# Stores of the hidden parts to DRAM moved from the sync queue to a GpSimd loop, with the sync engine's MLP weight prefetch simplified

A Trainium2 kernel in raw Bass, reviewed for correctness before it was run.

## The reference

~~~python
import jax, jax.numpy as jnp
from jax import lax
import numpy as np
D_MODEL = 1024
BATCH = 1
SEQ = 1024
DEPTH = 1
CTX_LEN = 256
GRID_W = 64
D_MIX = D_MODEL
GLA_WIDTH = D_MIX // 2
CONV_WIDTH = D_MIX // 4
POOL_WIDTH = D_MIX - GLA_WIDTH - CONV_WIDTH
GLA_HEADS = 4
GLA_DV = GLA_WIDTH // GLA_HEADS
GLA_DK = GLA_DV // 2
GLA_KEY_WIDTH = GLA_HEADS * GLA_DK
GATE_RANK = 16
GATE_TAU = 16.0
CHUNK = 64
CONV_K = 3
CONV_HEADS = 4
POOL_WINDOWS = (2, 4, 8, 16)
POOL_GROUP = POOL_WIDTH // len(POOL_WINDOWS)
D_FF = 4 * D_MODEL
N_MOD = 6
EPS = 1e-6
Q_OFF = 0
K_OFF = Q_OFF + GLA_KEY_WIDTH
V_OFF = K_OFF + GLA_KEY_WIDTH
G_OFF = V_OFF + GLA_WIDTH
R_OFF = G_OFF + 2 * GATE_RANK
CB_OFF = R_OFF + GLA_WIDTH
CC_OFF = CB_OFF + CONV_WIDTH
CH_OFF = CC_OFF + CONV_WIDTH
P_OFF = CH_OFF + CONV_WIDTH
IN_COLS = P_OFF + POOL_WIDTH
kernel_name = 'hybrid_gla_conv_pool_dit_trunk'
def rmsnorm(x, w):
    xf = x.astype(jnp.float32)
    y = xf * lax.rsqrt(jnp.mean(xf * xf, axis=-1, keepdims=True) + EPS)
    return (y * w.astype(jnp.float32)).astype(x.dtype)
def modulate(x, w, shift, scale):
    return rmsnorm(x, w) * (1 + scale) + shift
def adaln(cvec, w_mod, b_mod, n):
    m = jax.nn.silu(cvec) @ w_mod[:, : n * D_MODEL] + b_mod[: n * D_MODEL]
    return jnp.split(m, n, axis=-1)
def to_heads(t, h):
    b, n, w = t.shape
    return t.reshape(b, n, h, w // h).transpose(0, 2, 1, 3)
def rev(t):
    return jnp.flip(t, axis=2)
def gla_kvg(k_raw, v_raw, z_raw, gate_w, gate_b):
    k = to_heads(k_raw, GLA_HEADS).astype(jnp.float32)
    v = to_heads(v_raw, GLA_HEADS).astype(jnp.float32)
    gates = tuple(
        to_heads(jax.nn.log_sigmoid((z_raw[..., d * GATE_RANK:(d + 1) * GATE_RANK] @ gate_w[d]
                                     + gate_b[d]).astype(jnp.float32)) / GATE_TAU, GLA_HEADS)
        for d in range(2))
    return k, v, gates
def gla_chunked(q, k, v, g, s0):
    bsz, h, n, _ = q.shape
    nc = n // CHUNK
    ch = lambda t: t.reshape(bsz, h, nc, CHUNK, t.shape[-1])
    q, k, v, g = ch(q), ch(k), ch(v), ch(g)
    b = jnp.cumsum(g, axis=3)
    b_last = b[:, :, :, -1:, :]
    u = jnp.einsum('bhncd,bhnce->bhnde', k * jnp.exp(b_last - b), v)
    decay = jnp.exp(b_last[:, :, :, 0, :])
    def step(s, inp):
        u_n, a_n = inp
        return a_n[..., None] * s + u_n, s
    s_final, s_before = lax.scan(step, s0, (jnp.moveaxis(u, 2, 0), jnp.moveaxis(decay, 2, 0)))
    s_before = jnp.moveaxis(s_before, 0, 2)
    qe = q * jnp.exp(b)
    ki = k * jnp.exp(-b)
    tri = jnp.tril(jnp.ones((CHUNK, CHUNK), dtype=bool))
    a = jnp.where(tri, jnp.einsum('bhntd,bhnsd->bhnts', qe, ki), 0.0)
    o = jnp.einsum('bhnts,bhnse->bhnte', a, v) + jnp.einsum('bhntd,bhnde->bhnte', qe, s_before)
    return o.reshape(bsz, h, n, -1), s_final
def gla_final_state(k, v, g):
    gc = jnp.cumsum(g, axis=2)
    return jnp.einsum('bhnd,bhne->bhde', k * jnp.exp(gc[:, :, -1:, :] - gc), v)
def gla_bidir(q, k, v, gates, s_init):
    o_f, s_f = gla_chunked(q, k, v, gates[0], s_init[0])
    o_b, s_b = gla_chunked(rev(q), rev(k), rev(v), rev(gates[1]), s_init[1])
    return o_f + rev(o_b), (s_f, s_b)
def gla_out(o, r, norm_w):
    o = o * lax.rsqrt(jnp.mean(o * o, axis=-1, keepdims=True) + EPS) * norm_w.astype(jnp.float32)
    bsz, h, n, dv = o.shape
    o = o.transpose(0, 2, 1, 3).reshape(bsz, n, h * dv)
    return (o * jax.nn.silu(r.astype(jnp.float32))).astype(r.dtype)
def short_conv(bg, cg, hv, conv_w):
    z = cg * hv
    length = z.shape[-2]
    zp = jnp.pad(z, [(0, 0)] * (z.ndim - 2) + [(CONV_K // 2, CONV_K // 2), (0, 0)])
    y = sum(conv_w[j] * zp[..., j:j + length, :] for j in range(CONV_K))
    return bg * y
def multi_scale_pool(u, pool_w, pool_scale):
    length = u.shape[-2]
    uf = u.astype(jnp.float32)
    cs = jnp.concatenate([jnp.zeros_like(uf[..., :1, :]), jnp.cumsum(uf, axis=-2)], axis=-2)
    t = np.arange(length)
    outs = []
    for gi, w in enumerate(POOL_WINDOWS):
        lo = np.clip(t - w // 2, 0, length)
        hi = np.clip(t + w // 2, 0, length)
        sl = slice(gi * POOL_GROUP, (gi + 1) * POOL_GROUP)
        csg = cs[..., sl]
        mean = (jnp.take(csg, hi, axis=-2) - jnp.take(csg, lo, axis=-2)) / (hi - lo).astype(np.float32)[:, None]
        outs.append(mean - uf[..., sl])
    p = jnp.stack(outs, axis=-2)
    y = jnp.einsum('...lgc,gcd->...lgd', p, pool_w.astype(jnp.float32))
    y = y.reshape(y.shape[:-2] + (POOL_WIDTH,)) * pool_scale.astype(jnp.float32)
    return y.astype(u.dtype)
def mix_and_mlp(x, proj, o_gla, n_seg, g1, sh2, sc2, g2, norm2_w, gla_norm_w, conv_w, pool_w,
                pool_scale, w_out, w_mlp1, w_mlp2):
    bsz, n, _ = proj.shape
    seg = lambda t: t.reshape(bsz, n_seg, n // n_seg, t.shape[-1])
    y_gla = gla_out(o_gla, proj[..., R_OFF:CB_OFF], gla_norm_w)
    y_conv = short_conv(seg(proj[..., CB_OFF:CC_OFF]), seg(proj[..., CC_OFF:CH_OFF]),
                        seg(proj[..., CH_OFF:P_OFF]), conv_w).reshape(bsz, n, CONV_WIDTH)
    y_pool = multi_scale_pool(seg(proj[..., P_OFF:IN_COLS]), pool_w, pool_scale).reshape(bsz, n, POOL_WIDTH)
    mix = jnp.concatenate([y_gla, y_conv, y_pool], axis=-1) @ w_out
    x = x + g1 * mix
    h2 = modulate(x, norm2_w, sh2, sc2)
    return x + g2 * (jnp.square(jax.nn.relu(h2 @ w_mlp1)) @ w_mlp2)
def setup_inputs(seed: int = 0) -> dict:
    key = jax.random.key(seed)
    ks = jax.random.split(key, 20)
    f32 = jnp.float32
    nrm = lambda k, shape, s: jax.random.normal(k, shape, f32) * s
    return {
        'x': nrm(ks[0], (BATCH, SEQ, D_MODEL), 1.0),
        'c': nrm(ks[1], (BATCH, D_MODEL), 1.0),
        'ctx': nrm(ks[2], (BATCH, CTX_LEN, D_MODEL), 1.0),
        'c_ctx': nrm(ks[3], (D_MODEL,), 1.0),
        'w_mod': nrm(ks[4], (DEPTH, D_MODEL, N_MOD * D_MODEL), 0.5 * D_MODEL ** -0.5),
        'b_mod': nrm(ks[5], (DEPTH, N_MOD * D_MODEL), 0.02),
        'norm1_w': 1.0 + nrm(ks[6], (DEPTH, D_MODEL), 0.02),
        'norm2_w': 1.0 + nrm(ks[7], (DEPTH, D_MODEL), 0.02),
        'w_in': nrm(ks[8], (DEPTH, D_MODEL, IN_COLS), D_MODEL ** -0.5),
        'gla_gate_w': nrm(ks[9], (DEPTH, 2, GATE_RANK, GLA_KEY_WIDTH), GATE_RANK ** -0.5),
        'gla_gate_b': jax.random.uniform(ks[10], (DEPTH, 2, GLA_KEY_WIDTH), f32, 1.0, 5.0),
        'gla_norm_w': 1.0 + nrm(ks[11], (DEPTH, GLA_DV), 0.02),
        'conv_w': nrm(ks[12], (DEPTH, CONV_K, CONV_WIDTH), CONV_K ** -0.5),
        'pool_w': nrm(ks[13], (DEPTH, len(POOL_WINDOWS), POOL_GROUP, POOL_GROUP), POOL_GROUP ** -0.5),
        'pool_scale': 1.0 + nrm(ks[14], (DEPTH, POOL_WIDTH), 0.02),
        'w_out': nrm(ks[15], (DEPTH, D_MIX, D_MODEL), D_MIX ** -0.5),
        'w_mlp1': nrm(ks[16], (DEPTH, D_MODEL, D_FF), D_MODEL ** -0.5),
        'w_mlp2': nrm(ks[17], (DEPTH, D_FF, D_MODEL), D_FF ** -0.5),
        'final_norm_w': 1.0 + nrm(ks[18], (D_MODEL,), 0.02),
    }
def reference(x, c, ctx, c_ctx, w_mod, b_mod, norm1_w, norm2_w, w_in, gla_gate_w, gla_gate_b,
              gla_norm_w, conv_w, pool_w, pool_scale, w_out, w_mlp1, w_mlp2, final_norm_w):
    bsz, n, _ = x.shape
    rows = n // GRID_W
    xc = ctx
    for l in range(DEPTH):
        last = l == DEPTH - 1
        sh1, sc1, g1, sh2, sc2, g2 = [m[:, None, :] for m in adaln(c, w_mod[l], b_mod[l], N_MOD)]
        h = modulate(x, norm1_w[l], sh1, sc1)
        proj = h @ w_in[l]
        q = to_heads(proj[..., Q_OFF:K_OFF], GLA_HEADS).astype(jnp.float32) * GLA_DK ** -0.5
        k, v, gates = gla_kvg(proj[..., K_OFF:V_OFF], proj[..., V_OFF:G_OFF], proj[..., G_OFF:R_OFF],
                              gla_gate_w[l], gla_gate_b[l])
        if last:
            csh1, csc1 = adaln(c_ctx, w_mod[l], b_mod[l], 2)
            hc = modulate(xc, norm1_w[l], csh1, csc1)
            pc = hc @ w_in[l][:, K_OFF:R_OFF]
            kc, vc, gc = gla_kvg(pc[..., :V_OFF - K_OFF], pc[..., V_OFF - K_OFF:G_OFF - K_OFF],
                                 pc[..., G_OFF - K_OFF:], gla_gate_w[l], gla_gate_b[l])
            s_ctx = (gla_final_state(kc, vc, gc[0]), gla_final_state(rev(kc), rev(vc), rev(gc[1])))
        else:
            csh1, csc1, cg1, csh2, csc2, cg2 = adaln(c_ctx, w_mod[l], b_mod[l], N_MOD)
            hc = modulate(xc, norm1_w[l], csh1, csc1)
            pc = hc @ w_in[l]
            qc = to_heads(pc[..., Q_OFF:K_OFF], GLA_HEADS).astype(jnp.float32) * GLA_DK ** -0.5
            kc, vc, gc = gla_kvg(pc[..., K_OFF:V_OFF], pc[..., V_OFF:G_OFF], pc[..., G_OFF:R_OFF],
                                 gla_gate_w[l], gla_gate_b[l])
            s0 = jnp.zeros((bsz, GLA_HEADS, GLA_DK, GLA_DV), jnp.float32)
            oc, s_ctx = gla_bidir(qc, kc, vc, gc, (s0, s0))
            xc = mix_and_mlp(xc, pc, oc, 1, cg1, csh2, csc2, cg2, norm2_w[l], gla_norm_w[l], conv_w[l],
                             pool_w[l], pool_scale[l], w_out[l], w_mlp1[l], w_mlp2[l])
        o_lat, _ = gla_bidir(q, k, v, gates, s_ctx)
        x = mix_and_mlp(x, proj, o_lat, rows, g1, sh2, sc2, g2, norm2_w[l], gla_norm_w[l], conv_w[l],
                        pool_w[l], pool_scale[l], w_out[l], w_mlp1[l], w_mlp2[l])
    return rmsnorm(x, final_norm_w)
_drawn_inputs = setup_inputs
def setup_inputs(seed=0):
    import zlib
    import numpy as np
    out = dict(_drawn_inputs(seed))
    spreads = {}
    factors = {'norm1_w': 6.302,
     'norm2_w': 41.263,
     'gla_gate_w': 2.749,
     'gla_norm_w': 64.0,
     'pool_scale': 64.0,
     'final_norm_w': 8.427,
     'ctx': 5.58,
     'c_ctx': 8.0,
     'gla_gate_b': 3.481}
    for name, (base, spread) in spreads.items():
        noise = np.random.default_rng([zlib.crc32(name.encode()), seed]).standard_normal(out[name].shape)
        drawn = base * np.exp(spread * noise) if base else spread * noise
        out[name] = __import__('jax').numpy.asarray(drawn.astype(out[name].dtype))
    for name, factor in factors.items():
        out[name] = (out[name] * factor).astype(out[name].dtype)
    return out
~~~

## The kernel before

This version passed the check below.

Parts that the change does not touch are left out, as marked.

~~~python
from contextlib import ExitStack
import concourse.bass as bass
from concourse import mybir
F32 = mybir.dt.float32
F32R = mybir.dt.float32r
U8 = mybir.dt.uint8
U32 = mybir.dt.uint32
ALU = mybir.AluOpType
ACT = mybir.ActivationFunctionType
P = 128
D = 1024
KT = D // P
N = 1024
NC = 256
NA = N + NC
HALF = 512
HEADS, DK, DV = 4, 64, 128
CH = 64
NCH = N // CH
TT = N // P
SEG = 64
NSEG = N // SEG
PADW = SEG + 16
WINDOWS = (2, 4, 8, 16)
RANK = 16
TAU = 16.0
EPS = 1e-6
NFC = 4
CK = D
KIB = 1024
LINE = 256
PROJ = ["V0", "V1", "V2", "V3", "K0", "K1", "Q0", "Q1", "P0", "P1", "CC0", "CH0", "CB0",
        "R0", "R1", "CC1", "CH1", "R2", "R3", "CB1"]
NPROJ = len(PROJ)
MAIN = ["G", "V0", "g0", "V1", "g1", "V2", "g2", "V3", "g3"] + PROJ[4:]
M_OF = {name: m for m, name in enumerate(MAIN)}
M_OUT = len(MAIN)
M_MLP = M_OUT + KT
T_OUT = NPROJ
T_MLP = T_OUT + KT
NSTREAM = T_MLP + 2 * NFC * KT
LO_H2 = KT
LO_HID = LO_H2 + 2 * KT
NCK = 2 * NFC
NPART = 7
ACC_A, ACC_C, ACC_B = range(3)
PARTS = ((ACC_A, 0, 0, True), (ACC_C, 1, 1, True), (ACC_A, 0, 1, False), (ACC_C, 0, 1, False),
         (ACC_A, 1, 1, False), (ACC_B, 0, 0, True), (ACC_A, 1, 0, False))
ADDS_TO = {2: 0, 3: 1, 4: 2, 6: 4}
READ_BEFORE = {3: 2, 4: 1, 5: 0}
NPROD = 2 * NPART
NMP = 16
KP = KT // 2
HID_ORDER = (0, 5, 2, 1, 4, 3, 6)
HID_AT = {j: n for n, j in enumerate(HID_ORDER)}
T_ORDER = (0, 3, 4, 1, 2, 5, 6)
T_AT = {j: n for n, j in enumerate(T_ORDER)}
LAST_AT = {j: n for n, j in enumerate((0, 3, 1, 2, 5, 4, 6))}
LAST_LO_AT = {j: n for n, j in enumerate((0, 1, 3, 2, 5, 4, 6))}
def t_at(pair):
    return LAST_AT if isinstance(pair, int) and pair == NMP - 1 else T_AT
PLAIN = (0, 5, 2, 1)
SUMS = (2, 1, 4, 6)
PLAN = {}
# ... lines 65 to 81 left out
HEAD_AT = (9 * 8 + 3, 11 * 8 + 4, 13 * 8 + 5, 15 * 8)
OUT_AT = (10 * 8, 12 * 8, 14 * 8 + 1, 15 * 8 + 4)
UPD_AT = (0, 0, 11 * 8, 12 * 8 + 6)
CHAIN_AT = (7 * 8 + 1, 8 * 8 + 1, 11 * 8 + 5, 13 * 8 + 2)
MIX_AT = (9 * 8, 11 * 8 + 6, 13 * 8 + 2, 14 * 8 + 1)
BACK_AT = (8, 11, 12, 13)
# ... lines 88 to 103 left out
MODS_EARLY, MODS_LATE = (0, 2), (1, 3)
IN_GATES = ((0, 1), (2, 3), (4, 5), (6, 7))
MOD_SLOT = {34 + 4 * _i: KT + _i for _i in range(KT)}
NLATE = 2 * KT
for _g, _q in enumerate((36, 68)):
    put(_q // 8, _q % 8, "md", _g)
for _jobs in PLAN.values():
    _jobs.sort(key=lambda job: (job[0] != "O"))
MIX_ORDER = [0, 1, 6, 7, 4, 2, 3, 5]
GROUPS = 4
ROWS = 32 * GROUPS
FILL = (10, 2)
LOW_AT = 3
H_ORDER = (4, 5, 6, 7, 0, 1, 2, 3)
OUT_DVE = (6, 6)
OUT_POOL = tuple(KT - _n for _n in OUT_DVE)
OUT_ORDER = ((0, 1, 2, 6, 3, 7, 4, 5), (0, 1, 2, 3, 6, 4, 7, 5))
BANKED = ("vt", "kt", "kc", "cs", "u", "A", "ns", "pl", "md")
SMALL = [(_name, _j) for _j in range(KT) for _name in ("rows", "turn")]
# ... lines 123 to 125 left out
S_OF = {job: s for s, job in enumerate(SMALL)}
COLS = {}
# ... lines 128 to 133 left out
NSMALL = _at
NFIRST = COLS["inv"][0]
def hybrid_trunk(nc, wstream, wg_in, wm1, wm2, xt, ct, small_in, gw_in, out):
    ctx = ExitStack()
    with ctx:
# ... lines 139 to 150 left out
        HA = area(64 * KIB)
# ... lines 152 to 158 left out
        SMALL_AT = area(NSMALL * 4)
# ... lines 160 to 171 left out
        STATE = area(4 * P * 4)
        state = at("state", [P, HEADS, DV], F32, STATE)
        wg_parts = at("wg_parts", [P, KT, 4 * RANK], F32R, STATE)
        PM = area(NSEG * PADW)
        pmask = at("pmask", [P, NSEG, PADW], U8, PM)
        wg = at("wg", [P, KT, 32], F32, PM)
        EARLY = area(4 * KIB)
# ... lines 179 to 186 left out
        ZB = area(16 * KIB)
        ZC = area(16 * KIB)
        ZA = area(16 * KIB)
        ZD = area(8 * KIB)
        ZE = area(16 * KIB)
        ZT = area(16 * KIB)
        ZF = cursor[0]
# ... lines 194 to 232 left out
        X = at("X", [P, KT, N], F32, ZB)
        h_hi = [at("h_hi0", [P, KT, HALF], F32R, ZA + 16 * KIB), at("h_hi1", [P, KT, HALF], F32R, HA)]
        h_lo = [at("h_lo0", [P, KT, HALF], F32R, ZB), at("h_lo1", [P, KT, HALF], F32R, HA + 16 * KIB)]
        SUM_AT = {1: HA + 32 * KIB, 2: HA + 48 * KIB, 4: ZA, 6: ZB + 16 * KIB}
        h_sum = {j: at(f"h_sum{j}", [P, 2, KP, HALF], F32R, SUM_AT[j]) for j in SUMS}
        h_raw = {j: at(f"h_raw{j}", [P, KP, HALF], F32, SUM_AT[j] + 8 * KIB) for j in SUMS}
        ZG = ZA + 64 * KIB
# ... lines 240 to 248 left out
        LATE = ZB - 12 * KIB
# ... lines 250 to 252 left out
        W_AT = {0: LATE, 5: LATE + 4 * KIB, 1: LATE + 8 * KIB, 2: ZA + 32 * KIB, 3: ZA + 36 * KIB, 4: ZA + 48 * KIB,
# ... lines 254 to 256 left out
        STAGE_AT = {0: w_hi_at, 3: HA, 5: HA + 4 * KIB, 1: HA + 16 * KIB, 2: HA + 20 * KIB, 4: ZA + 40 * KIB, 6: ZA + 44 * KIB}
        stage = [at(f"stage{n}", [P, 2, HALF], F32R, STAGE_AT[n]) for n in range(NPART)]
        T_EVEN = ((ZA, ZA + 4 * KIB), (ZA + 8 * KIB, ZA + 12 * KIB), (HA + 8 * KIB, HA + 12 * KIB),
                  (HA + 24 * KIB, HA + 28 * KIB), (ZB + 16 * KIB, ZB + 20 * KIB), (ZB + 24 * KIB, ZB + 28 * KIB),
                  (w_lo_at, w_lo_at + 4 * KIB))
        T_LAST = {0: HA + 48 * KIB, 3: HA + 52 * KIB, 1: HA + 56 * KIB, 5: HA + 60 * KIB, 2: HA + 32 * KIB,
                  4: HA + 36 * KIB, 6: HA + 40 * KIB}
        stage_last = [at(f"stage_last{n}", [P, 2, HALF], F32R, T_LAST[n]) for n in range(NPART)]
        t_even = [[at(f"t_even{n}_{b}", [P, 2, HALF], F32R, T_EVEN[n][b]) for b in range(2)] for n in range(NPART)]
        tset = [t_even, [[stage[n], stage_last[n]] for n in range(NPART)]]
        XR_AT = {0: ZA + 16 * KIB, 1: ZA + 20 * KIB, 2: ZB, 3: ZB + 4 * KIB, 4: ZA + 24 * KIB, 5: ZA + 28 * KIB,
                 6: ZB + 8 * KIB, 7: ZB + 12 * KIB}
        XR = [at(f"XR{m}", [P, N], F32, XR_AT[m]) for m in range(KT)]
        RAW_AT = (ZA + 56 * KIB, raw_at)
# ... lines 271 to 273 left out
        hidden_kept = nc.dram_tensor("hidden_kept", (NMP, NPART, P, 2 * HALF), F32, kind="Internal")
        x_kept = nc.dram_tensor("x_kept", (KT, P, N), F32, kind="Internal")
        main = ctx.enter_context(nc.psum_tensor("main", [P, 2, N], F32))
        ob = ctx.enter_context(nc.psum_tensor("ob", [P, N], F32))
        sm = ctx.enter_context(nc.psum_tensor("sm", [P, 2, HALF], F32))
        def sem(name):
            return ctx.enter_context(nc.semaphore(name))
# ... lines 281 to 383 left out
        t_hi = sem("t_hi")
        t_lo = sem("t_lo")
        t_stored = [sem(f"t_stored{n}") for n in range(NPART)]
        t_loaded = [sem(f"t_loaded{n}") for n in range(NPART)]
        prod_done = sem("prod_done")
# ... lines 389 to 429 left out
        def mix_block(k):
            if k < 4:
                return y_gla(k), by_tile
            return (yconv[:, k - 4, :] if k < 6 else ypool[:, k - 6, :]), (lambda ap: ap)
        def mix_parts(k):
            n = MIX_ORDER.index(k)
# ... lines 436 to 468 left out
        def sources(odd):
            return (hid_block(odd, 0, 0), t_tmp[:, 0, :], t_tmp[:, 1, :], hid_block(odd, 1, 1), hid_block(odd, 0, 1),
                    hid_block(odd, 1, 0), t_tmp[:, 0, :])
        def stream1(pair):
            return T_MLP + 16 * (pair // 4) + 2 * (pair % 4)
        block = ctx.enter_context(nc.Block())
        @block.sync
        def _(sp):
# ... lines 477 to 484 left out
                sp.dma_start(raw[:, t % 2, :, :].rearrange("p k c -> p (k c)"), wstream[t]).then_inc(raw_loaded[t % 2], 16)
            def load_mod(n):
                if n >= 2:
                    sp.wait_ge(mod_taken, n - 1)
                sp.dma_start(mbuf[:, n % 2, :], wm2[MODS_EARLY[n // KT], n % KT]).then_inc(mbuf_loaded[n % 2], 16)
            sp.dma_start(xs[:, :, N:NA], ct).then_inc(ctx_loaded, 16)
            for k in range(KT):
                sp.dma_start(xs[:, k, 0:N], xt[k]).then_inc(x_wmod_loaded[k], 16)
            load_wmod(0)
            sp.dma_start(wg[:, :, :].rearrange("p k c -> p (k c)"), wg_in).then_inc(wg_loaded, 16)
            load_wmod(1)
            load_tile(0)
            for j in range(2, KT):
                load_wmod(j)
            sp.dma_start(gw[:, :, :].rearrange("r h c -> r (h c)"), gw_in).then_inc(gw_loaded, 16)
            sp.dma_start(small[:, NFIRST:NSMALL], small_in[:, NFIRST:NSMALL]).then_inc(masks_loaded, 16)
            for t in range(1, 4):
                load_tile(t)
            sp.wait_ge(h1_lo, 2 * KT)
            slot = {n: KT * (j + 1) + 1 for j, part in enumerate(IN_GATES) for n in part}
            slot.update({n: q for q, n in MOD_SLOT.items()})
            loads = [(slot[max(n - 2, 0)], 0, load_mod, n) for n in range(2 * KT)]
            loads += [(KT * (t - 3) + 3, 1, load_tile, t) for t in range(4, T_OUT + 2)]
            for _, _, load, n in sorted(loads, key=lambda x: (x[0], x[1], x[3])):
                load(n)
            sp.wait_ge(o_done, 2 * HEADS)
            sp.dma_start(X[:, 0:4, :], xt[0:4].rearrange("k p n -> p k n")).then_inc(x2_loaded[0], 16)
            load_tile(T_OUT + 2)
            def load_late(i):
                if i >= 4:
                    sp.wait_ge(late_taken, i - 3)
                sp.dma_start(mbuf_late[:, i % 4, :], wm2[MODS_LATE[i % 2], i // 2]).then_inc(late_loaded[i % 4], 16)
            sp.wait_ge(lo_made, KT)
            for i in range(4):
                load_late(i)
            load_tile(T_OUT + 3)
            sp.dma_start(X[:, 4:8, :], xt[4:8].rearrange("k p n -> p k n")).then_inc(x2_loaded[1], 16)
            for i in range(4, 6):
                load_late(i)
            load_tile(T_OUT + 4)
            for i in range(6, 10):
                load_late(i)
            def keep_x(n, first, last):
                for m in range(first, last):
                    if m < KT - 2:
                        sp.wait_ge(main_free[1 - m % 2], m // 2 + ((M_OUT + m % 2) // 2 + 1))
                    else:
                        sp.wait_ge(res_half, m - (KT - 2) + 1)
                        sp.wait_ge(main_free[1 - m % 2], (M_OUT + m) // 2 + 1)
                sp.dma_start(x_kept[first:last].rearrange("k p n -> p k n"), X[:, first:last, :]).then_inc(x_stored[n], 16)
            def load_w1(pair, b, stream):
                for row in range(2):
                    sp.dma_start(raw1[b][:, row, :, :].rearrange("p k c -> p (k c)"),
                                 wstream[bass.ds(stream + row, 1)].rearrange("a p c -> p (a c)")).then_inc(w1_loaded[b], 16)
            def load_w2(s, stream, odd):
                sp.dma_start(raw2[s][:, :, :], wstream[bass.ds(stream, 4)][:, :, odd * HALF:(odd + 1) * HALF]
                             .rearrange("m p c -> p m c")).then_inc(w2_loaded[s], 16)
            def keep_hidden(pair, j):
                sp.wait_ge(t_lo, pair * NPART + (T_AT[j] + 1))
                sp.dma_start(hidden_kept[bass.ds(pair, 1), j].rearrange("a p c -> p (a c)"),
                             stage[j][:, :, :].rearrange("p x n -> p (x n)").bitcast(F32)).then_inc(t_stored[j], 16)
            def load_hidden(c, odd, j, b):
                sp.dma_start(tset[odd][j][b][:, :, :].rearrange("p x n -> p (x n)").bitcast(F32),
                             hidden_kept[bass.ds(c * 2 + b, 1), j].rearrange("a p c -> p (a c)")).then_inc(t_loaded[j], 16)
            def load_x(m):
                sp.dma_start(XR[m][:, :], x_kept[m]).then_inc(x_back[m // 4], 16)
            for t in range(T_OUT + 5, T_MLP + 2):
                load_tile(t)
                for i in range(2 * (t - T_OUT), min(2 * (t - T_OUT) + 2, NLATE)):
                    load_late(i)
                if t == T_OUT + 6:
                    keep_x(0, 0, 4)
            keep_x(1, 4, 6)
            sp.wait_ge(split_done, T_MLP + 1)
            sp.dma_start(raw1[1][:, 0, :, :].rearrange("p k c -> p (k c)"), wstream[stream1(1)]).then_inc(w1_loaded[1], 16)
            keep_x(2, 6, 8)
            sp.wait_ge(split_done, T_MLP + 2)
            sp.dma_start(raw1[1][:, 1, :, :].rearrange("p k c -> p (k c)"), wstream[stream1(1) + 1]).then_inc(w1_loaded[1], 16)
            sp.wait_ge(sum_made, 1 + 3 * KP)
            load_w1(2, 0, stream1(2))
            sp.wait_ge(plain_lo, 4)
            load_w1(3, 1, stream1(3))
            def load_next(i, load):
                sp.wait_ge(w1_lo, i * NPART - NPART)
                load()
            load_next(2, lambda: load_w1(4, 0, stream1(4)))
            for j in T_ORDER:
                keep_hidden(0, j)
            for i in (3, 4):
                for j in T_ORDER:
                    keep_hidden(i - 2, j)
                load_next(i, lambda: load_w1(i + 2, i % 2, stream1(i + 2)))
            for j in T_ORDER:
                keep_hidden(3, j)
            def period(i, load):
                for j in T_ORDER[:5]:
                    keep_hidden(i - 1, j)
                load_next(i, load)
                for j in T_ORDER[5:]:
                    keep_hidden(i - 1, j)
            with sp.Fori(0, 2) as q:
                for b in range(4):
                    period(q * 4 + (5 + b), lambda: load_w1(q * 4 + (7 + b), (5 + b) % 2, q * 16 + (stream1(7 + b))))
            period(NMP - 3, lambda: load_w1(NMP - 1, 1, stream1(NMP - 1)))
            last_half = T_MLP + 16 * (NFC - 1) + 8
            period(NMP - 2, lambda: load_w2(0, last_half, 1))
            done = (NMP - 3) * NPART
            for n in range(3):
                sp.wait_ge(x_stored[n], 16)
            sp.wait_ge(hid_prod, done + HID_AT[0] + 1)
            for m in range(4):
                load_x(m)
            sp.wait_ge(hid_prod, done + HID_AT[5] + 1)
            for m in range(4, KT):
                load_x(m)
            sp.wait_ge(w1_lo, (NMP - 2) * NPART)
            load_w2(1, last_half + 4, 1)
            for j in range(NPART):
                sp.wait_ge(t_stored[j], 16 * (NMP - 2))
            freed = {0: HID_AT[4], 2: HID_AT[3], 4: HID_AT[6]}
            for j in range(NPART):
                if j == 4:
                    sp.wait_ge(w2_lo, NPART)
                    load_w2(0, T_MLP + 8, 0)
                if j in freed:
                    sp.wait_ge(hid_prod, done + freed[j] + 1)
                if j == 6:
                    sp.wait_ge(t_lo, NMP * NPART)
                for b in range(2):
                    load_hidden(0, 0, j, b)
            sp.wait_ge(w2_lo, 2 * NPART)
            load_w2(1, T_MLP + 12, 0)
            def chunk(c, odd, stream):
                sp.wait_ge(w2_lo, c * (2 * NPART) + NPART)
                load_w2(0, stream, odd)
                for j in range(NPART):
                    sp.wait_ge(prod_done, c * (2 * NPROD) + (2 * j + 2))
                    for b in range(2):
                        load_hidden(c, odd, j, b)
                sp.wait_ge(w2_lo, c * (2 * NPART) + 2 * NPART)
                load_w2(1, stream + 4, odd)
            with sp.Fori(0, 3) as q:
                chunk(q * 2 + 1, 1, q * 16 + (T_MLP + 8))
                chunk(q * 2 + 2, 0, q * 16 + (T_MLP + 24))
            for n, half in enumerate((1, 0)):
                cols = slice(half * HALF, (half + 1) * HALF)
                for k in OUT_ORDER[n]:
                    if k < OUT_DVE[n]:
                        sp.wait_ge(out_made, sum(OUT_DVE[:n]) + k + 1)
                    else:
                        sp.wait_ge(out_made_act, sum(OUT_POOL[:n]) + k - OUT_DVE[n] + 1)
                    sp.dma_start(out[k][:, cols], XR[k][:, cols]).then_inc(out_stored, 16)
            sp.wait_ge(out_stored, 16 * 2 * KT)
        @block.gpsimd
        def _(pool):
            link = chain(pool, pool_chain)
            pool.memset(silu_wide[:, :, :], 0.0).then_inc(wide_cleared, 1)
            pool.wait_ge(small_in_done, 16)
            link(pool.memset(gmask[:, :], 1))
            pool.memset(gmask[:, 0:N + 1:CH], 0).then_inc(masks_made, 1)
            pool.wait_ge(wg_loaded, 16)
            hi, lo = wg_parts[:, :, 0:2 * RANK], wg_parts[:, :, 2 * RANK:4 * RANK]
            link(pool.tensor_scalar(hi, wg[:, :, :], 1.0, None, ALU.mult))
# ... lines 648 to 652 left out
                pool.tensor_tensor(w_lo[:, b, :, :], raw[:, b, :, :], w_hi[:, b, :, :].bitcast(F32),
                                   ALU.subtract).then_inc(split_done, 1)
            def backward_states(h):
                if h <= 1:
                    pool.wait_ge(*((masks_made, 2), (pads_made, 2))[h])
                for i in (2, 3):
                    pool.wait_ge(*small_freed(S_OF[("u", h, i)]))
                for q in range(NCH - 1):
                    c = NCH - 1 - q
                    if q >= 1:
                        pool.wait_ge(states_backward, (NCH - 1) * h + q)
                    pool.tensor_tensor(scaled_state[DK:P, :], tst[DK:P, h % 2, c, :], decay[DK:P, h, c:c + 1].broadcast_to([DK, DV]),
                                       ALU.mult).then_inc(states_scaled, 1)
                    pool.wait_ge(states_scaled, (NCH - 1) * h + q + 1)
                    pool.tensor_tensor(tst[DK:P, h % 2, c - 1, :], tst[DK:P, h % 2, c - 1, :], scaled_state[DK:P, :],
                                       ALU.add).then_inc(states_backward, 1)
            for t in range(NPROJ):
                if t == BACK_AT[0]:
                    backward_states(0)
                    pool.wait_ge(states_backward, NCH - 1)
                if PROJ[t] == "P0":
                    pool.wait_ge(small_done, S_OF[("cs", 1)] + 1)
                    pool.wait_ge(gate_exp, HEADS)
                    pool.memset(a_f[:, :, :], 0.0)
                    pool.memset(a_b[:, :, :], 0.0)
                    pool.memset(upad[:, :, :], 0.0).then_inc(pads_made, 1)
                if t >= 2 and PROJ[t - 2] in ("P0", "P1"):
                    i = int(PROJ[t - 2][1])
                    pool.wait_ge(summed, i + 1)
                    pool.wait_ge(masks_loaded, 16)
                    y = ypool[:, i, :].rearrange("p (s t) -> p s t", t=SEG)
                    a = COLS["inv"][0] + i * SEG
                    link(pool.tensor_tensor(y, y, small[:, a:a + SEG].unsqueeze(1).broadcast_to([P, NSEG, SEG]), ALU.mult))
                    pool.tensor_tensor(y, y, upad[:, :, 9:9 + SEG], ALU.subtract).then_inc(pooled, 1)
                    if i == 1:
                        pool.wait_ge(pooled, 2)
                        pool.memset(zpad[:, :, :], 0.0).then_inc(pads_made, 1)
                if t == 0:
                    pool.wait_ge(wg_split, 1)
                    link(pool.memset(pmask[:, :, :], 1))
                    pool.memset(pmask[:, :, 0], 0).then_inc(masks_made, 1)
                for h in range(1, HEADS):
                    if t == BACK_AT[h]:
                        backward_states(h)
                        pool.wait_ge(states_backward, (NCH - 1) * (h + 1))
            pool.wait_ge(split_done, T_OUT)
            pool.wait_ge(raw_loaded[T_OUT % 2], 16 * (T_OUT // 2 + 1))
            pool.wait_ge(tile_done, stream_free(T_OUT - 2))
            split(T_OUT % 2, T_OUT + 1, hi_made)
            pool.wait_ge(split_done, T_OUT + 2)
            def split_pairs(first, last):
                with pool.Fori(first, last) as i:
                    for b in range(2):
                        pool.wait_ge(raw_loaded[b], i * 16 + 16)
                        pool.wait_ge(tile_done, i * 2 + (b - 2 + M_OUT - T_OUT + 1))
                        split(b, i * 2 + (b + 1), hi_made)
            split_pairs(T_OUT // 2 + 1, T_MLP // 2)
            def part_sums(v, s):
                pool.wait_ge(w2_loaded[s], v * 8 + (16 - 8 * s))
                pool.wait_ge(w2_lo, v * NPART + (4 - NPART))
                a11, a12, a21, a22 = quarter(s, 0, 0), quarter(s, 0, 1), quarter(s, 1, 0), quarter(s, 1, 1)
                sums = part_sum[:, :, :, :]
                pool.tensor_tensor(sums, a21, a22, ALU.add).then_inc(w2_sum, 1)
                pool.tensor_tensor(a21, a11, a21, ALU.subtract).then_inc(w2_sum, 1)
                pool.wait_ge(w2_sum, v * 4 + 1)
                pool.wait_ge(w2_lo, v * NPART + 1)
                pool.tensor_tensor(a11, sums, a11, ALU.subtract).then_inc(w2_sum, 1)
                pool.wait_ge(w2_sum, v * 4 + 3)
                pool.wait_ge(w2_lo, v * NPART + 2)
                pool.tensor_tensor(sums, a12, a11, ALU.subtract).then_inc(w2_sum, 1)
            part_sums(1, 1)
            with pool.Fori(1, NCK) as q:
                part_sums(q * 2, 0)
                part_sums(q * 2 + 1, 1)
            sqx_sum = acc2[:, :]
            for m in range(1, 4):
                pool.wait_ge(sq3_made, m + 1)
                if m > 1:
                    pool.wait_ge(sqx_summed, m - 1)
                pool.tensor_tensor(sqx_sum, sqx[:, 0, :] if m == 1 else sqx_sum, sqx[:, m, :], ALU.add).then_inc(sqx_summed, 1)
            for n, half in enumerate((1, 0)):
                cols = slice(half * HALF, (half + 1) * HALF)
                pool.wait_ge(rs3_copied, n + 1)
                for k in range(OUT_DVE[n], KT):
                    pool.tensor_tensor(XR[k][:, cols], XR[k][:, cols], rs2[:, cols], ALU.mult).then_inc(out_scaled, 1)
        @block.tensor
        def _(pe):
            def of_a(k):
                return a_hi[:, k, :], a_lo[:, k, :]
            def product(bank, slot, parts, order=range(KT), ready=None, after=None):
                for n, k in enumerate(order):
                    if ready is not None:
                        ready(n, k)
                    first, last = n == 0, n == KT - 1
                    h, l = parts(k)
                    for w, x, begin, end in ((w_hi, h, first, False), (w_hi, l, False, False), (w_lo, h, False, last)):
                        for half in range(2):
                            ins = pe.matmul(main[:, bank, half * HALF:(half + 1) * HALF], w[:, slot, k, :],
                                            x[:, half * HALF:(half + 1) * HALF], start=begin, stop=end)
                    if after is not None and not last:
                        after(k)
                ins.then_inc(tile_done, 1)
            def half_product(bank, slot, parts, half, order=range(KT), ready=None, within=None, beside=None):
                for n, k in enumerate(order):
                    if ready is not None:
                        ready(half, n)
                    if beside is not None:
                        beside(n)
                    if within is not None and n == 3:
                        within()
                    h, l = parts(k)
                    for w, x, begin, end in ((w_hi, h, n == 0, False), (w_hi, l, False, False),
                                             (w_lo, h, False, n == KT - 1)):
                        ins = pe.matmul(main[:, bank, half * HALF:(half + 1) * HALF], w[:, slot, k, :],
                                        x[:, half * HALF:(half + 1) * HALF], start=begin, stop=end)
# ... lines 768 to 1037 left out
            out_pair((M_OUT - 2) // 2 + 1, T_OUT + 1, True)
            with pe.Fori(1, KT // 2 - 1) as i:
                out_pair(i + ((M_OUT - 2) // 2 + 1), i * 2 + (T_OUT + 1), False)
            def turned_late(n):
# ... lines 1042 to 1049 left out
            def last_pair(m_free, t_ready, acc_made, nth, s_out, parts, order=range(KT)):
                for b in range(2):
                    pe.wait_ge(split_done, t_ready + b)
                    pe.wait_ge(main_free[1 - b], m_free + b)
                    half_product(1 - b, b, parts, 0, order).then_inc(half_done, 1)
                half_product(1, 0, parts, 1, order, within=lambda: squares_summed(acc_made, nth, s_out, 0),
                             beside=turned_late).then_inc(tile_done, 1)
                half_product(0, 1, parts, 1, order).then_inc(tile_done, 1)
# ... lines 1058 to 1130 left out
            hidden_products(3, 1, 2)
            with pe.Fori(2, 7) as q:
                hidden_products(q * 2, 0)
                hidden_products(q * 2 + 1, 1)
            hidden_products(NMP - 2, 0)
            hidden_products(NMP - 1, 1)
            def second_products(s, c, odd, first, between=None):
                v7, v14 = c * (2 * NPART) + s * NPART, c * (2 * NPROD) + s * NPROD
                for j, (acc, _, _, begins) in enumerate(PARTS):
                    pe.wait_ge(w2_lo, v7 + (j + 1))
                    if first and s == 0:
                        if j == 0:
                            pe.wait_ge(plain_relu, 4)
                        if j == 5:
                            pe.wait_ge(hid_relu, 3 * (NMP - 2))
                    elif first and j == 0:
                        pe.wait_ge(y_added, 3 * (NMP - 2))
                    elif s == 0 and j == 0:
                        pe.wait_ge(x_added, c * (2 * NPROD) - NPROD)
# ... lines 1150 to 1155 left out
                    if s == 0:
                        if first:
                            pe.wait_ge(t_lo, (NMP - 1) * NPART + max(LAST_LO_AT[i] for i in range(j + 1)) + 1)
                        else:
                            pe.wait_ge(t_loaded[j], c * 32)
# ... lines 1161 to 1183 left out
            chunk(0, 1, first=True)
            with pe.Fori(0, 3) as q:
                chunk(q * 2 + 1, 0)
                chunk(q * 2 + 2, 1)
            chunk(NCK - 1, 0, between=lambda: last_sums(0, 1))
            last_sums(1, 0)
        @block.scalar
        def _(act):
# ... lines 1192 to 1421 left out
            def residual_squares(m0, acc_made, sq_made, nth, sums_done, rs_made, before, between, after):
                def square(i, b):
                    act.wait_ge(main_free[1 - b], i + ((m0 + b) // 2 + 1))
                    act.wait_ge(acc_made, i * 2 + (b + 1))
                    xk = X[:, bass.ds(i * 2 + b, 1), :]
                    act.activation(sq2[:, :].unsqueeze(1), xk, ACT.Square).then_inc(sq_made, 1)
                    if nth == 0:
                        act.activation(xg[:, :, bass.ds(i * 2 + b, 1), :],
                                       X[:, bass.ds(i * 2 + b, 1), :].rearrange("p k (h c) -> p h k c", h=2), ACT.Copy,
                                       scale=gain2[:, bass.ds(i * 2 + b, 1)]).then_inc(xg_made, 1)
                with act.Fori(0, KT // 2 - 1) as i:
                    for b in range(2):
                        square(i, b)
# ... lines 1435 to 1515 left out
            def w2_high(u, s, j, first=False):
                if first:
                    act.wait_ge(hid_prod, (NMP - 3) * NPART + HID_AT[j] + 1)
                else:
                    act.wait_ge(prod_done, u * NPROD + (2 * j + 2 - NPROD))
# ... lines 1521 to 1542 left out
            def t_high(pair, odd, j, kind=""):
# ... lines 1544 to 1554 left out
                elif kind == "last":
                    act.wait_ge(hid_prod, (NMP - 3) * NPART + (HID_AT[2 if LAST_AT[j] < 4 else 1] + 1))
                else:
                    act.wait_ge(t_stored[j], pair * 16)
                act.activation((stage_last if kind == "last" else stage)[j][:, 0, :], sources(odd)[j], ACT.Copy).then_inc(t_hi, 1)
            def copy_out(i, odd, n, acc, at, row, half):
                act.wait_ge(hid_prod, i * NPART + (at + 1 - 2 * NPART))
# ... lines 1562 to 1575 left out
            def block_free(i, j, sums=0):
                if sums:
                    act.wait_ge(t_sum, i * 4 + (sums - 8))
                act.wait_ge(t_lo, i * NPART + (T_AT[j] + 1 - 2 * NPART))
            t_high(0, 0, 0, "first")
            t_high(0, 0, 3, "first")
# ... lines 1582 to 1663 left out
            t_high(4, 0, 3)
            def period(i, odd, kind=""):
                prev, old, new = i - 1, 1 - odd, 1 - odd
                last = kind == "last"
# ... lines 1668 to 1692 left out
                if not last:
                    w1_high(i + 1, 1, new)
                for j in T_ORDER[:2]:
                    t_high(i, odd, j, "last" if last else "")
                if last:
                    t_high(i, odd, 1, "last")
                    w2_high(0, 0, 2, True)
            period(5, 1, "fifth")
            with act.Fori(3, 7) as q:
                period(q * 2, 0)
                period(q * 2 + 1, 1)
            period(NMP - 2, 0)
            period(NMP - 1, 1, "last")
            last_block(NMP - 1, 1)
            t_high(NMP - 1, 1, 2, "last")
            w2_high(0, 0, 3, True)
            t_high(NMP - 1, 1, 5, "last")
            w2_high(0, 0, 4, True)
            t_high(NMP - 1, 1, 4, "last")
            w2_high(0, 0, 5, True)
            t_high(NMP - 1, 1, 6, "last")
            w2_high(0, 0, 6, True)
            for s in (1, 0):
                for j in range(NPART):
                    w2_high(2 - s, s, j)
            def chunk(c, last=False):
                for s in range(1 if last else 2):
                    for j in range(NPART):
                        w2_high(c * 2 + (s + 1), 1 - s, j)
            with act.Fori(1, NCK - 1) as c:
                chunk(c)
            chunk(NCK - 1, True)
# ... lines 1725 to 1750 left out
        def _(dve):
# ... lines 1752 to 2013 left out
            def residual(m0, g, acc_made, sq_made, nth, before, between):
                dve.memset(acc2[:, :], 0.0).then_inc(acc_made, 1)
                dve.wait_ge(acc_made, 1)
                def add(i, b):
                    dve.wait_ge(tile_done, i * 2 + (m0 + b + 1))
                    xk = X[:, bass.ds(i * 2 + b, 1), :]
                    stt(out=xk, in0=main[:, 1 - b:2 - b, :], scalar=mods[:, g, bass.ds(i * 2 + b, 1)], in1=xk,
                        op0=ALU.mult, op1=ALU.add).then_inc(main_free[1 - b], 1)
                    dve.wait_ge(sq_made, i * 2 + (b + 1))
# ... lines 2023 to 2127 left out
            def part_sums2(v, s, steps):
# ... lines 2129 to 2131 left out
                for step in steps:
                    if step == 0:
                        dve.wait_ge(w2_loaded[s], v * 8 + (16 - 8 * s))
                        if first:
                            dve.wait_ge(w1_lo, (NMP - 3) * NPART + HID_AT[3] + 1)
                        else:
                            dve.wait_ge(w2_lo, v * NPART + (4 - NPART))
# ... lines 2139 to 2161 left out
            def t_made(pair, odd, n, kind=""):
                b11, b12, b21, b22 = (hid_block(odd, row, half) for row in range(2) for half in range(2))
                s1, s2 = t_tmp[:, 0, :], t_tmp[:, 1, :]
                if n == 1:
                    if kind == "first":
                        dve.wait_ge(plain_sq, 2)
                    else:
# ... lines 2169 to 2173 left out
                        dve.wait_ge(t_hi, pair * NPART)
                        dve.wait_ge(t_lo, pair * NPART)
                    ins = tt(s1, b12, b11, ALU.subtract)
                elif n == 2:
# ... lines 2178 to 2183 left out
                else:
                    if not kind:
                        dve.wait_ge(hid_sq, pair * 3 - 3)
                    dve.wait_ge(t_hi, pair * NPART + (t_at(pair)[1] + 1))
                    last = isinstance(pair, int) and pair == NMP - 1
                    dve.wait_ge(t_lo, pair * NPART + ((LAST_LO_AT if last else T_AT)[1] + 1))
                    dve.wait_ge(t_sum, pair * 4 + 3)
                    ins = tt(s1, b21, s2, ALU.subtract)
                ins.then_inc(t_sum, 1)
            def t_low(pair, odd, j, kind=""):
                y = (stage_last if kind == "last" else stage)[j]
                dve.wait_ge(t_hi, pair * NPART + (t_at(pair)[j] + 1))
                tt(y[:, 1, :], sources(odd)[j], y[:, 0, :].bitcast(F32), ALU.subtract).then_inc(t_lo, 1)
            def add_out(i, odd, n, acc, at, row, half):
                dve.wait_ge(hid_prod, i * NPART + (at + 1 - 2 * NPART))
# ... lines 2199 to 2314 left out
            t_low(3, 1, 6)
            def period(i, odd, kind=""):
                prev, old, new = i - 1, 1 - odd, 1 - odd
                last = kind == "last"
# ... lines 2319 to 2345 left out
                if last:
                    w2_low(0, 0, 0)
                    part_sums2(0, 0, (2,))
                    third_out(i, odd, lambda: t_low(i, odd, 0, kind))
                    t_made(i, odd, 1)
                    w2_low(0, 0, 1)
                    part_sums2(0, 0, (3,))
                    t_low(i, odd, 1, kind)
                else:
                    third_out(i, odd)
                    w1_low(i + 1, 1, new)
                    for j in T_ORDER[:2]:
                        t_low(i, odd, j)
            period(5, 1, "fifth")
            with dve.Fori(3, 7) as q:
                period(q * 2, 0)
                period(q * 2 + 1, 1)
            period(NMP - 2, 0)
            period(NMP - 1, 1, "last")
            def read(c, s, j, pairs=(0, 1)):
                acc, row, half, _ = PARTS[j]
# ... lines 2367 to 2375 left out
            def chunk(c, last=False):
                for s in range(2):
# ... lines 2378 to 2385 left out
                    if not (last and s == 1):
                        w2_low(u, 1 - s, NPART - 1)
            last_pair = NMP - 1
            t_made(last_pair, 1, 2)
            t_low(last_pair, 1, 3, "last")
# ... lines 2391 to 2423 left out
            w2_low(2, 0, NPART - 1)
            with dve.Fori(1, NCK - 1) as c:
                chunk(c)
            chunk(NCK - 1, True)
# ... lines 2428 to 2453 left out
def kernel(**inputs):
    import numpy as np
    from concourse import bacc
    from concourse.bass_utils import run_bass_kernel_spmd
# ... lines 2458 to 2514 left out
    args = [nc.dram_tensor(k, v.shape, mybir.dt.from_np(v.dtype), kind="ExternalInput").ap() for k, v in arrays.items()]
    out = nc.dram_tensor("out", (KT, P, N), F32, kind="ExternalOutput").ap()
# ... lines 2517 to 2520 left out
~~~

## The change

During the first MLP product, the seven staged parts of most hidden pairs are saved to `hidden_kept`, so that the second product can load them again. The change takes these stores off the sync engine, where they were interleaved with the weight loads, and issues them from GpSimd, which is idle between its last `split` and its first `part_sums`. One rolled loop over pairs replaces the hand-placed stores. The sync engine's prefetch through `load_next` then waits only on `w1_lo`, so these weight loads no longer queue behind a wait for `t_lo`.

~~~diff
--- before.py
+++ after.py
@@ -538,12 +538,8 @@
                                  wstream[bass.ds(stream + row, 1)].rearrange("a p c -> p (a c)")).then_inc(w1_loaded[b], 16)
             def load_w2(s, stream, odd):
                 sp.dma_start(raw2[s][:, :, :], wstream[bass.ds(stream, 4)][:, :, odd * HALF:(odd + 1) * HALF]
                              .rearrange("m p c -> p m c")).then_inc(w2_loaded[s], 16)
-            def keep_hidden(pair, j):
-                sp.wait_ge(t_lo, pair * NPART + (T_AT[j] + 1))
-                sp.dma_start(hidden_kept[bass.ds(pair, 1), j].rearrange("a p c -> p (a c)"),
-                             stage[j][:, :, :].rearrange("p x n -> p (x n)").bitcast(F32)).then_inc(t_stored[j], 16)
             def load_hidden(c, odd, j, b):
                 sp.dma_start(tset[odd][j][b][:, :, :].rearrange("p x n -> p (x n)").bitcast(F32),
                              hidden_kept[bass.ds(c * 2 + b, 1), j].rearrange("a p c -> p (a c)")).then_inc(t_loaded[j], 16)
             def load_x(m):
@@ -566,29 +562,16 @@
             load_w1(3, 1, stream1(3))
             def load_next(i, load):
                 sp.wait_ge(w1_lo, i * NPART - NPART)
                 load()
-            load_next(2, lambda: load_w1(4, 0, stream1(4)))
-            for j in T_ORDER:
-                keep_hidden(0, j)
-            for i in (3, 4):
-                for j in T_ORDER:
-                    keep_hidden(i - 2, j)
+            for i in (2, 3, 4):
                 load_next(i, lambda: load_w1(i + 2, i % 2, stream1(i + 2)))
-            for j in T_ORDER:
-                keep_hidden(3, j)
-            def period(i, load):
-                for j in T_ORDER[:5]:
-                    keep_hidden(i - 1, j)
-                load_next(i, load)
-                for j in T_ORDER[5:]:
-                    keep_hidden(i - 1, j)
             with sp.Fori(0, 2) as q:
                 for b in range(4):
-                    period(q * 4 + (5 + b), lambda: load_w1(q * 4 + (7 + b), (5 + b) % 2, q * 16 + (stream1(7 + b))))
-            period(NMP - 3, lambda: load_w1(NMP - 1, 1, stream1(NMP - 1)))
+                    load_next(q * 4 + (5 + b), lambda: load_w1(q * 4 + (7 + b), (5 + b) % 2, q * 16 + (stream1(7 + b))))
+            load_next(NMP - 3, lambda: load_w1(NMP - 1, 1, stream1(NMP - 1)))
             last_half = T_MLP + 16 * (NFC - 1) + 8
-            period(NMP - 2, lambda: load_w2(0, last_half, 1))
+            load_next(NMP - 2, lambda: load_w2(0, last_half, 1))
             done = (NMP - 3) * NPART
             for n in range(3):
                 sp.wait_ge(x_stored[n], 16)
             sp.wait_ge(hid_prod, done + HID_AT[0] + 1)
@@ -706,8 +689,15 @@
                         pool.wait_ge(raw_loaded[b], i * 16 + 16)
                         pool.wait_ge(tile_done, i * 2 + (b - 2 + M_OUT - T_OUT + 1))
                         split(b, i * 2 + (b + 1), hi_made)
             split_pairs(T_OUT // 2 + 1, T_MLP // 2)
+            def keep_hidden(pair, j):
+                pool.wait_ge(t_lo, pair * NPART + (T_AT[j] + 1))
+                pool.dma_start(hidden_kept[bass.ds(pair, 1), j].rearrange("a p c -> p (a c)"),
+                             stage[j][:, :, :].rearrange("p x n -> p (x n)").bitcast(F32)).then_inc(t_stored[j], 16)
+            with pool.Fori(0, NMP - 1) as i:
+                for j in T_ORDER:
+                    keep_hidden(i, j)
             def part_sums(v, s):
                 pool.wait_ge(w2_loaded[s], v * 8 + (16 - 8 * s))
                 pool.wait_ge(w2_lo, v * NPART + (4 - NPART))
                 a11, a12, a21, a22 = quarter(s, 0, 0), quarter(s, 0, 1), quarter(s, 1, 0), quarter(s, 1, 1)
~~~

## The check

The check is the build for the chip, then a run in the instruction-level simulator with its race detector on. The run must end, and the outputs must be finite and agree with the reference within bounds. The ways it can end:

A. it passes
B. a data race: two accesses to the same memory (SBUF, PSUM or DRAM) that nothing orders, a PSUM bank conflict among them
C. a semaphore race: a wait that different increments can meet, or an increment or clear that is not ordered with a wait and can change what the wait sees
D. deadlock or hang: instructions wait on each other for ever, whether the build finds the cycle, the simulator stops, or the run times out
E. NaN or inf turns up in an output or on the way
F. wrong values: finite, but they differ from the reference by more than the check allows
G. a read of memory that was never written or still holds another tile's data, or an access out of bounds
H. the build refuses the kernel: no space, an operand or instruction that the hardware rules do not allow, or a check of the builder such as low-precision accumulation
I. the chip stops the program with an error

## The review, before the run

**Store order and `t_lo`.** Each store waits for `t_lo` at `pair * NPART + (T_AT[j] + 1)`, in `T_ORDER`, which is the order in which DVE's `t_low` increments. Only DVE increments `t_lo`, so the RAW on `stage[j]` is closed.

**Reuse of `stage[j]` between pairs.** ACT's `t_high` runs `act.wait_ge(t_stored[j], pair * 16)` before it overwrites `stage[j]`. Pair i therefore waits for the stores of pairs 0..i-1. Store i on `t_stored[j]` is issued only after that wait has passed, so two stores on one semaphore are never in flight together. No threshold is met by mixed increments.

**Trip count.** This is the doubtful place. The old code stored pair 0, then 1 and 2 (`i - 2` for 3, 4), then 3. `period(5..12)` stored 4..11, and periods 13 and 14 stored 12 and 13. That is 14 pairs, 0..13.

The other side agrees with 14. `sp.wait_ge(t_stored[j], 16 * (NMP - 2))` is 224, and `load_hidden` reads at most pair 6*2+1 = 13. Pairs 14 and 15 stay in SBUF for the first second-layer chunk.

The new loop is `pool.Fori(0, NMP - 1)`. Its end is exclusive, as `sp.Fori(0, 2)` covering periods 5..12 shows. It runs i = 0..14, so pair 14 gets an extra store of each `stage[j]`, raising `t_stored[j]` to 240.

**Who waits for 240?** No code does.
- ACT's largest visible wait is for pair 14, at 224. Pair 15 takes the `"last"` branch, which waits on `hid_prod` and writes `stage_last`.
- SP waits for 224.
- Elided code is unchanged and passed when the semaphore stopped at 224, so it cannot wait for more.

**What overwrites `stage[j]` next?** `tset[1]` is `[stage[n], stage_last[n]]`. `chunk(1, 1, ...)` therefore calls `load_hidden(1, 1, j, 0)`, a DMA write into `stage[j]`. It is gated by `prod_done >= 28 + 2j + 2`, which orders it after PE's reads.

GpSimd's issue of the store may precede that point through `part_sums` and `w2_sum`, but issue is not completion. The DMA page of the Trainium skill says that only the full completion increment orders a DMA's accesses, and that DMAs are otherwise unordered. Nothing consumes the 15th store's increment, so its read of `stage[j]` is unordered with SP's write. In time they are far apart, and `hidden_kept[14]` is never read, so values would probably be right. A detector that works by ordering should still report it.

**Deadlock.** The loop's last wait is `t_lo >= 105`. `part_sums(1, 1)` needs `w2_lo >= 4`, and DVE starts `w2_low` only near the end of period 15, after pair 14's `t_low`. Nothing in periods 2..14 needs GpSimd beyond its stores. No cycle.

**Weight loads.** `load_next` keeps `w1_lo >= 7i - 7`, which covers pair i's last read of `raw1[i % 2]`. The first `load_next(2)` already ran with no store wait before it. Dropping the `t_lo` waits removes no needed edge. `load_w2(0, last_half, 1)` keeps its 91.

**XR loads and `t_even`.** These still wait for `x_stored`, `hid_prod` and `t_stored >= 224`. The `t_even` addresses do not overlap `STAGE_AT`. Safe.

**DRAM.** `hidden_kept` has 16 pairs, so index 14 is in bounds. Loads wait for the 14 stores they need.

**Build.** There is no cast or transpose, so a GpSimd DMA is legal. The register-held DRAM index has the same form as on SP. The descriptor scratch in SBUF is not visible here, which leaves a small risk.

**Numerics.** Unchanged.

Least trust: the bound of `pool.Fori(0, NMP - 1)` against the 224 that everyone waits for.

A 14%, B 72%, C 5%, D 2%, E 0%, F 1%, G 1%, H 4%, I 1%.
Forecast: B.

## The result

The version failed with a data race.

~~~text
RaceCondition: Single-core race (core 0)
WRITE(stage0_156) without proper synchronization with prior op READ(stage0_156) that updates t_stored0 to 240, but this WRITE only waited on t_stored0 >= 224. Both are SDMA packets (numbered per (queue, engine) ring, over the whole run, in the order their producers registered them): prior is packets on SWDGE queue 0 (qPoolDynamic) engines 0,1,2,3,4,5,6,7,8,9,10,11,12,13,14,15 (#98 on engine 0); current is packets on HWDGE queue of SP (qSPDynamicHW) engines 0,1,2,3,4,5,6,7,8,9,10,11,12,13,14,15 (#145 on engine 0): different DMA queues, and nothing but a waited semaphore orders packets across qu [cut]
Prior Instruction I-1149 :  PL DMACopy out=[dt.float32@hidden_kept_set:R[Pool_tmp_1147][[1024, 128], [1, 1024]], R64[Pool_bcreg1_lo:Pool_bcreg1_hi]] in=[dt.float32@stage0_156_set:[[1024, 128], [1, 1024]], R64[Pool_bcreg1_lo:Pool_bcreg1_hi]] queue=qPoolDynamic mode=Copy oob_is_err=True cce_op=AluOpType.bypass single_packet=False ant_dge_precooked=False  update:S[t_stored0]+=16
Current Instruction I-561 :  SP DMACopy out=[dt.float32@stage0_156_set:[[1024, 128], [1, 1024]], R64[SP_bcreg0_lo:SP_bcreg0_hi]] in=[dt.float32@hidden_kept_set:R[SP_tmp_559][[1024, 128], [1, 1024]], R64[SP_bcreg0_lo:SP_bcreg0_hi]] queue=qSPDynamicHW mode=Copy oob_is_err=True cce_op=AluOpType.bypass single_packet=False ant_dge_precooked=True  update:S[t_loaded0]+=16
~~~

## The repair

A later version passed the same check. Against the failing version:

~~~diff
--- before.py
+++ after.py
@@ -577,19 +577,19 @@
             sp.wait_ge(hid_prod, done + HID_AT[0] + 1)
             for m in range(4):
                 load_x(m)
             sp.wait_ge(hid_prod, done + HID_AT[5] + 1)
             for m in range(4, KT):
                 load_x(m)
             sp.wait_ge(w1_lo, (NMP - 2) * NPART)
             load_w2(1, last_half + 4, 1)
             for j in range(NPART):
-                sp.wait_ge(t_stored[j], 16 * (NMP - 2))
+                sp.wait_ge(t_stored[j], 16 * (NMP - 1))
             freed = {0: HID_AT[4], 2: HID_AT[3], 4: HID_AT[6]}
             for j in range(NPART):
                 if j == 4:
                     sp.wait_ge(w2_lo, NPART)
                     load_w2(0, T_MLP + 8, 0)
                 if j in freed:
                     sp.wait_ge(hid_prod, done + freed[j] + 1)
                 if j == 6:
                     sp.wait_ge(t_lo, NMP * NPART)
~~~

## Why

**Fault.** The stores that SP used to issue covered 14 pairs. They were `keep_hidden(0, j)`, then `keep_hidden(i - 2, j)` for 3 and 4, then `keep_hidden(3, j)`, and then `keep_hidden(i - 1, j)` in the periods 5 to 14. That is pairs 0 to 13, so each `t_stored[j]` ended at 14 * 16 = 224. SP's wait matched that count: `sp.wait_ge(t_stored[j], 16 * (NMP - 2))`.

The new loop is `with pool.Fori(0, NMP - 1) as i:`. With `NMP = 16` it runs 15 trips, i = 0 to 14, and ends each `t_stored[j]` at 240. SP's wait was left at 224. The 15th store of each part, for pair 14, therefore completes with an increment that no wait in the failing version is shown to need. ACT's wait for pair 14 is `act.wait_ge(t_stored[j], pair * 16)`, which is again 224, and pair 15 takes the `"last"` branch into `stage_last`.

**How the message arises.** `tset[1][0][0]` is `stage[0]`. Inside SP's last `Fori`, `chunk(q * 2 + 1, 1, ...)` calls `load_hidden(c, odd, j, b)` with odd = 1. For j = 0 and b = 0 that is a DMA write into `stage[0]`, the tool's I-561.

Its direct waits before that load are `w2_lo` and `prod_done`, which follow the compute engines. They do not follow the completion of pair 14's store on the GpSimd queue. The latest thing SP knew of that store's semaphore was 224. The checker names exactly this: the read "updates t_stored0 to 240, but this WRITE only waited on t_stored0 >= 224". The value 240 is reached by the 15th store, so the reader is the store of pair 14. The number #98 agrees if the ring counts from zero and holds one packet for each of these stores and nothing else: 14 * 7 = 98, and `T_ORDER` begins with 0.

GpSimd goes on to `part_sums` after issuing the store, so its later increments show that the store was issued and not that it finished. The Trainium skill's page "DMA: Bandwidth & Descriptors" says that the issuing engine must wait on the earlier DMA's completion semaphore, because the queue or engine gives no such order.

**Repair.** Its only changed line raises SP's wait to `16 * (NMP - 1)` = 240. It stands before the first `load_hidden`, so SP now knows that all 15 stores of all seven parts have finished before any DMA writes into `stage`. This is a real ordering and a cure, and the version with it passed. It also shows that waiting there for pair 14's stores does not deadlock. No other line of the repair changes code.

The loop still makes seven stores that nothing visible uses. Loads reach at most index 6 * 2 + 1 = 13, while pair 14 is consumed from `stage` in SBUF. Ending the loop at `NMP - 2` would restore the old count of 14 and let the wait of 224 stand (not run).

**Not settled.** The message names only `stage0`. The other six parts have the same shape, but only this one report is shown. The message is also cut before its end. Moving the stores to GpSimd is not itself shown to be at fault, since the later version keeps them there and passes.

## On a chip

On this code the race would probably not harm the output: if the SP load overtook the store, the store would put wrong bytes into `hidden_kept[14]`, and no visible load reads past index 13. The missing order is real on a chip too, since the skill's DMA page says that only a waited completion semaphore orders two DMAs; that the damage stays in dead data rests on the code shown, and no chip run is shown.

## The review in hindsight

The review was right in letter and cause. The step that decided it was counting the old stores one by one to reach 14, and then reading the new bound as i = 0..14, "raising `t_stored[j]` to 240". It then asked "Who waits for 240?" and searched for the next writer of `stage[j]`, which it found through `tset[1]` in `chunk(1, 1, ...)`. Both numbers and both DMAs appear in the tool's message.

It also kept issue and completion apart: "issue is not completion". Without that step, the order through `part_sums` and `w2_sum` could have been taken as enough. Its remark that values would probably be right fits the code and agrees with its 1% for F. No real flaw shows.

## What to carry to other kernels

When hand-placed DMA stores are folded into one loop, count the old trips and the new ones, and compare the semaphore's final value with every wait on it. If the waits keep the old count, an extra trip leaves a last increment that no wait covers, and the next write to that buffer can then race with the extra DMA, even if the data it stores is never used. Progress of the issuing engine alone does not show that its DMA has finished; a wait for the full completion count does, and where several DMAs in flight share the semaphore, an intermediate count does not tell which of them has landed.
